# A change to a kernel

A Trainium2 kernel in raw Bass. Each change is traced through the code before it is run; then its result is given, and at the end why.

## The inputs

From the reference program:

~~~python
D_MODEL = 1024
BATCH = 1
SEQ = 512
DEPTH = 1
HEAD_DIM = 64
N_DIFF_HEADS = 4
DIFF_V_DIM = 2 * HEAD_DIM
N_SB_HEADS = 8
DIFF_QK_WIDTH = N_DIFF_HEADS * 2 * HEAD_DIM
DIFF_V_WIDTH = N_DIFF_HEADS * DIFF_V_DIM
SB_WIDTH = N_SB_HEADS * HEAD_DIM
MIX_WIDTH = DIFF_V_WIDTH + SB_WIDTH
QKV_WIDTH = 2 * DIFF_QK_WIDTH + DIFF_V_WIDTH + 3 * SB_WIDTH
QKV_SPLITS = (DIFF_QK_WIDTH, 2 * DIFF_QK_WIDTH, 2 * DIFF_QK_WIDTH + DIFF_V_WIDTH,
              2 * DIFF_QK_WIDTH + DIFF_V_WIDTH + SB_WIDTH,
              2 * DIFF_QK_WIDTH + DIFF_V_WIDTH + 2 * SB_WIDTH)
D_FF = 2816
CONV_WIDTH = 3
N_BUCKETS = 32
MAX_DISTANCE = 128
Q_BLOCK = 128
RMS_EPS = 1e-6
MIX_WIDTH_2 = D_MODEL
NSA_HEADS = MIX_WIDTH_2 // 2 // HEAD_DIM
NSA_KV_HEADS = 2
SWA_HEADS = MIX_WIDTH_2 // 2 // HEAD_DIM
SWA_KV_HEADS = 2
CMP_BLOCK = 32
CMP_STRIDE = 16
CMP_HIDDEN = 256
SEL_BLOCK = 64
SEL_TOPK = 16
SEL_Q_CHUNK = 64
NSA_WINDOW = 512
SWA_WINDOW = 128
BAND_BLOCK = 128
N_NSA_BRANCHES = 3
def setup_inputs(seed=0):
    out = dict(first_inputs(seed))
    for name, value in second_inputs(seed + 1).items():
        if name != "x":
            out[name + "_2"] = value
    return out
def setup_inputs(seed=0):
    import zlib
    import numpy as np
    out = dict(_drawn_inputs(seed))
    spreads = {}
    factors = {'lambda_q1': 3.721,
     'lambda_k1': 2.7,
     'lambda_q2': 64.0,
     'conv_b': 6.533,
     'cmp_k_pos_2': 27.021,
     'cmp_k_b1_2': 64.0,
     'cmp_v_b1_2': 21.551,
     'swa_sinks_2': 6.992}
    for name, (base, spread) in spreads.items():
        noise = np.random.default_rng([zlib.crc32(name.encode()), seed]).standard_normal(out[name].shape)
        drawn = base * np.exp(spread * noise) if base else spread * noise
        out[name] = jnp.asarray(drawn.astype(out[name].dtype))
    for name, factor in factors.items():
        out[name] = (out[name] * factor).astype(out[name].dtype)
    return out
~~~

## The kernel

This version passes the check below. Parts that the changes do not touch are left out, as marked.

~~~python
from contextlib import ExitStack
import math
import numpy as np
import concourse.bass as bass
from concourse import mybir
F32 = mybir.dt.float32
F32R = mybir.dt.float32r
I32 = mybir.dt.int32
ALU = mybir.AluOpType
ACT = mybir.ActivationFunctionType
AX_X = mybir.AxisListType.X
P = 128
T = 512
# ... lines 14 to 16 left out
HD = 64
# ... lines 18 to 20 left out
RING = 6
AHEAD = RING - 1
DEEP = 4
# ... lines 24 to 31 left out
NCMP = (T - CMP_BLOCK) // CMP_STRIDE + 1
# ... lines 33 to 79 left out
MIX_AT = {n: i for i, n in enumerate(("q0", "q1", "q2", "q3", "ks", "kw", "kc", "vc",
                                      "qb0", "qb1", "qb2", "qb3", "kb"))}
CMP_AT = {f"{n}{t}": 4 * s + t for s, n in enumerate(("cmp_k", "cmp_v")) for t in range(4)}
MIX_FIRST = ["ks", "kw", "q0", "q1"]
FILL2_TASKS = (["kc", "vc", "q2"] + [f"cmp_k{t}" for t in range(4)] + ["q3"]
               + [f"cmp_v{t}" for t in range(4)] + ["kb", "qb0", "qb1", "qb2", "qb3"])
# ... lines 86 to 119 left out
        at = d[large == b]
# ... lines 121 to 123 left out
def build(nc, weights, x_t, params, rows, table_t, bias_line, out_t):
    with ExitStack() as top:
# ... lines 126 to 140 left out
        ident = sb("ident", [P, P])
# ... lines 142 to 158 left out
        with ExitStack() as scope:
# ... lines 160 to 166 left out
            with ExitStack() as inner:
                K_f = sb("K_f", [P, 2, T], ctx=inner)
                QF = sb("QF", [P, 6, T], ctx=inner)
# ... lines 170 to 175 left out
            O = sb("O", [P, TB, D], ctx=scope)
# ... lines 177 to 185 left out
        W, WT = sq, tmp
# ... lines 187 to 196 left out
        HOME2 = {"ks": K_f[:, 0, :], "kw": K_f[:, 1, :], "kb": B_f[:, :], "kc": QF[:, 0, :], "vc": QF[:, 1, :]}
# ... lines 198 to 202 left out
        def cmp_PT(h):
            return scratch[:, bass.ts(h, P)]
# ... lines 205 to 207 left out
        PS = top.enter_context(nc.psum_tensor("PS", [P, 8, T], F32))
# ... lines 209 to 241 left out
        STAT = 6
# ... lines 243 to 338 left out
        def dve_norm(dve, n, wait=True):
# ... lines 340 to 343 left out
        def pe_first(pe, n, u0, units, late=0):
            for part in ([range(units - late), range(units - late, units)] if late else [range(units)]):
                pe.wait_ge(lo_done, u0 + part[-1] + 1)
                for k in range(KC):
                    pe.wait_ge(n.hi, k + 1)
                    c = n.order[k]
                    for j in part:
                        for w in (w_hi, w_lo):
                            pe.matmul(PS[:, j, :], w[:, (u0 + j) % RING, bass.ts(c, P)], H_hi[:, c, :],
                                      start=(k == 0 and w is w_hi), stop=False)
            for j in range(units):
                for k in range(KC):
# ... lines 356 to 358 left out
                    m = pe.matmul(PS[:, j, :], w_hi[:, (u0 + j) % RING, bass.ts(c, P)], H_lo[:, c, :],
# ... lines 360 to 381 left out
        def pe_chunk(pe, slot, bank, hi=H_hi, lo=H_lo):
            for k in range(KC):
                m = split_matmul(pe, PS[:, bank, :], slot, bass.ts(k, P), hi[:, k, :], lo[:, k, :],
                                 k == 0, k == KC - 1)
            m.then_inc(unit_done, 1)
        def pe_token_unit(pe, u, t, banks, width, free=None):
            for tb in range(TB):
                for kk in range(2):
# ... lines 390 to 392 left out
                    hh, hl = H_hi[:, k, bass.ts(tb, P)], H_lo[:, k, bass.ts(tb, P)]
# ... lines 394 to 407 left out
        def pool_lo(pool, u):
            slot = u % RING
            pool.wait_ge(hi_done, u + 1)
            for half in range(2):
                cols = bass.ts(half, T)
# ... lines 413 to 425 left out
        def pe_ffn(pe, inst, u_up, u_dn, norm):
# ... lines 427 to 434 left out
            for f in range(FC - 2):
# ... lines 436 to 438 left out
                for at, m in enumerate(FIRST_ORDER if f == 0 else range(KC)):
                    if f == 0 and at in (2, 4, 6):
                        pe.wait_ge(zs, z0 + 2 * FC - 6 + at)
                    mm = split_matmul(pe, PS[:, m, :], slot, bass.ts(m, P), A_hi[:, f % DEEP, :], A_lo[:, f % DEEP, :],
                                      f == 0, False)
                mm.then_inc(unit_done, 1)
            pe.wait_ge(lo_done, u_dn + FC)
            for m in LAST_ORDER[inst]:
                for f in (FC - 2, FC - 1):
                    if m == LAST_ORDER[inst][0]:
                        pe.wait_ge(a_lo_done, inst * FC + f + 1)
                    mm = split_matmul(pe, PS[:, m, :], (u_dn + f) % RING, bass.ts(m, P), A_hi[:, f % DEEP, :],
                                      A_lo[:, f % DEEP, :], False, f == FC - 1)
                mm.then_inc(y_done[inst], 1)
# ... lines 453 to 550 left out
            return HOME2[f"q{p}" if p < 4 else f"qb{p - 4}"]
        def half_map(q, k, m, i, k0, nk):
            rows = slice(m * HD, (m + 1) * HD)
            return q[rows, bass.ts(i, P)], k[rows, k0:k0 + nk]
        def pieces(nk):
            width = P if nk <= 2 * P else 2 * P
            return [slice(a, min(a + width, nk)) for a in range(0, nk, width)]
        def item(items, **what):
            items.append(Item(**what))
        items1, items2, groups1, groups2 = [], [], [], []
        for p, (kind, c) in enumerate(GROUPS1):
            q, k = chunk1(2 * p), chunk1(2 * p + 1)
            groups1.append(len(items1))
            for i in reversed(range(TB)) if p == 7 else range(TB):
                k0, nk, s0 = full(i)
                if kind == "diff":
                    item(items1, kind="diff", i=i, keys=(k0, nk), group=p,
                         maps=[half_map(q, k, m, i, k0, nk) for m in range(2)],
                         bias=strip[:, c, s0:s0 + nk],
                         v=[V[:, 0, kb, bass.ts(c, P)] for kb in range(nk // P)],
                         out=O[:, i, bass.ts(c, P)])
                else:
                    for m in range(2):
                        h = 2 * c + m
                        item(items1, kind="sb", i=i, keys=(k0, nk), group=p,
                             maps=[half_map(q, k, m, i, k0, nk)],
                             v=[V[:, 1, kb, bass.ts(h, HD)] for kb in range(nk // P)],
                             out=O[:, i, T + h * HD:T + (h + 1) * HD])
        for p in range(8):
            c, q = p % 4, queries2(p)
            groups2.append(len(items2))
            for i in range(TB):
                if p < 4:
                    k0, nk, s0 = full(i)
                    for branch in range(2):
                        k = HOME2[("ks", "kw")[branch]]
                        for g in range(2):
                            h = 4 * g + c
                            item(items2, kind="soft", i=i, keys=(k0, nk), group=p,
                                 maps=[half_map(q, k, g, i, k0, nk)],
                                 bias=strip[:, h, s0:s0 + nk],
                                 v=[V[:, 0, kb, branch * P + g * HD:branch * P + (g + 1) * HD] for kb in range(nk // P)],
                                 out=O[:, i, bass.ts(h, HD)], add=(branch == 1),
                                 gate=gates[:, i, 3 * h + 1 + branch:3 * h + 2 + branch], sink=None)
                else:
                    k0, nk = max(i - 1, 0) * P, min(i + 1, 2) * P
                    k = HOME2["kb"]
                    for g in range(2):
                        h = 4 * g + c
                        item(items2, kind="soft", i=i, keys=(k0, nk), group=p,
                             maps=[half_map(q, k, g, i, k0, nk)],
                             bias=swa_strip(h)[:, 256 - nk:256],
                             v=[V[:, 0, k0 // P + kb, 2 * P + g * HD:2 * P + (g + 1) * HD] for kb in range(nk // P)],
                             out=O[:, i, T + h * HD:T + (h + 1) * HD], add=False, gate=None,
                             sink=row[:, ROW_SINK + h:ROW_SINK + h + 1])
        for items in (items1, items2):
            pre, at = 0, 0
            for n, it in enumerate(items):
                it.n = n
                it.map0 = at
                at += len(it.maps)
                it.bank = [(it.map0 + m) % 3 for m in range(len(it.maps))]
                it.dv = it.out.shape[-1]
                it.st = stat[:, n % 4, :]
                pre += it.kind == "sb"
                it.pre = pre
                it.exps = n + 1 - pre
        class Attn:
            def __init__(self, name, items, groups, scale):
                self.name, self.items, self.groups, self.scale = name, items, groups, scale
                self.hooks = {"pe0": {}, "pe": {}, "act0": {}, "act": {}, "dve0": {}, "dve": {}, "pool": {}}
                self.qk_done = sem(f"{name}_qk_done")
                self.s_read = sem(f"{name}_s_read")
                self.pre_done = sem(f"{name}_pre_done")
                self.exp_done = sem(f"{name}_exp_done")
                self.comb = sem(f"{name}_comb")
                self.turned = sem(f"{name}_turned")
                self.wt_ready = sem(f"{name}_wt_ready")
                self.pv_done = sem(f"{name}_pv_done")
                self.o_done = sem(f"{name}_o_done")
# ... lines 631 to 637 stand in the diff
            if a is at1:
                eng.wait_ge(qk_evac[0], 2 * group + 2)
            else:
                names = [f"q{group}" if group < 4 else f"qb{group - 4}"]
                names += ["ks", "kw"] if group < 4 else ["kb"]
                eng.wait_ge(qk_evac[1], 1 + max(EVAC2.index(name) for name in names))
        def hook(a, engine, step, what):
            a.hooks[engine].setdefault(step, []).append(what)
        def dve_chunk(dve, ci):
            if ci >= 8:
                dve.wait_ge(at1.qk_done, groups1[ci // 2 - 3])
            wait_unit(dve, chunk_unit(ci))
            dve.scalar_tensor_tensor(out=chunk1(ci), in0=PS[:, CHUNK_BANK[ci], :], scalar=1.0 if ci % 2 else SCALE,
                                     in1=rstd[:, :], op0=ALU.mult, op1=ALU.mult).then_inc(qk_evac[0], 1)
        for ci in range(4, 16):
            at = filled(FILL1, 24 * (ci - 3)) + 1
            hook(at1, "dve0", at, lambda dve, ci=ci: dve_chunk(dve, ci))
            at = NEXT_LATE.get(ci, at + 1)
            hook(at1, "act", at, lambda act, ci=ci: act_next(act, chunk_unit(ci)))
            hook(at1, "pool", at, lambda pool, ci=ci: pool_lo(pool, chunk_unit(ci) + AHEAD))
        def dve_evac2(dve, name):
            u = fill2_unit(name) if name in FILL2_TASKS else U_MIX + MIX_FIRST.index(name)
            wait_unit(dve, u)
            dve.tensor_tensor(HOME2[name], PS[:, BANK2.get(name, 6), :], rstd[:, :], ALU.mult).then_inc(qk_evac[1], 1)
        for e, name in enumerate(FILL2_TASKS):
            at = filled(FILL2, fill2_steps(name)) + 1
            hook(at2, "act", at + 1, lambda act, u=U_FILL2 + e: act_next(act, u))
            hook(at2, "pool", at + 1, lambda pool, u=U_FILL2 + e: pool_lo(pool, u + AHEAD))
            if name in MIX_AT:
                hook(at2, "dve0", at, lambda dve, name=name: dve_evac2(dve, name))
        hook(at1, "pe0", 2, lambda pe: pe.wait_ge(v_ready[0], 2 * TB))
# ... lines 669 to 674 stand in the diff
                for _ in range(count):
                    next(fill, None)
            for n in range(len(items) + 3):
                f = per_item[n] if n < len(per_item) else 0
                early, late = f if isinstance(f, tuple) else (f - f // 2, f // 2)
                for what in a.hooks["pe0"].get(n, []):
                    what(pe)
                it = items[n] if n < len(items) else None
                if it is not None and n in a.groups:
                    wait_evac(pe, a, it.group)
                if it is not None and (it.kind == "diff" or n % 2 == 0):
                    pair = [it] if it.kind == "diff" else [it, items[n + 1]]
                    maps = [(x, m) for x in pair for m in range(len(x.maps))]
                    if it.map0 >= 2:
                        pe.wait_ge(a.s_read, it.map0 - 1)
                    for cols in pieces(it.nk):
                        last = cols.stop == it.nk
                        for x, m in maps:
                            q, k = x.maps[m]
                            mm = pe.matmul(PS[:, x.bank[m], cols], q, k[:, cols], start=True,
                                           stop=(not last or x.kind != "sb"))
                            if last and (x.kind == "soft" or m == 1):
                                mm.then_inc(a.qk_done, 1)
                    if it.kind == "sb":
                        for x, m in maps:
                            pe.matmul(PS[:, x.bank[0], x.nk - P:x.nk], ident_r[:, :], mask_r[:, :],
                                      start=False, stop=True).then_inc(a.qk_done, 1)
                run_fill(early)
                if 2 <= n < len(items) + 2:
                    it = items[n - 2]
                    if it.kind == "sb":
# ... lines 706 to 724 stand in the diff
                    what(pe)
        def act_attn(act, a, link, after):
            items = a.items
            for n in range(len(items) + 2):
                for what in a.hooks["act0"].get(n, []):
                    what(act)
                if n < len(items) and items[n].kind == "sb":
                    it = items[n]
                    if n >= 2 and items[n - 2].kind == "diff":
                        act.wait_ge(a.comb, items[n - 2].exps)
                    elif n >= 2:
                        act.wait_ge(a.s_read, items[n - 2].map0 + 1)
                    act.wait_ge(a.qk_done, n + 1)
                    z = LM(0, n)[:, 0:it.nk]
                    c = link(act.activation(z, PS[:, it.bank[0], 0:it.nk], ACT.Abs))
                    after(c)
                    c = link(act.activation(z, z, ACT.Exp, scale=-1.0))
                    after(c)
                    act.activation(z, z, ACT.Ln, bias=1.0).then_inc(a.pre_done, 1)
                if 1 <= n < len(items) + 1 and items[n - 1].kind != "sb":
                    it = items[n - 1]
                    if it.kind != "diff" and it.n >= 2:
                        act.wait_ge(a.turned, it.n - 1)
                    act.wait_ge(a.s_read, it.map0 + len(it.maps))
                    if it.kind == "diff":
                        for m in range(2):
                            z = LM(m, it.n)[:, 0:it.nk]
                            x = act.activation(z, z, ACT.Exp, bias=it.st[:, 2 + m:3 + m], scale=-1.0,
                                               accum_out=it.st[:, 4 + m:5 + m])
                        x.then_inc(a.exp_done, 1)
                    else:
                        if it.sink is not None:
                            act.activation(it.st[:, 5:6], it.sink, ACT.Exp, bias=it.st[:, 2:3], scale=-1.0)
                        act.activation(W[:, it.n % 2, 0:it.nk], LM(0, it.n)[:, 0:it.nk], ACT.Exp,
                                       bias=it.st[:, 2:3], scale=-1.0, accum_out=it.st[:, 4:5]).then_inc(a.exp_done, 1)
                if n >= 2:
                    it = items[n - 2]
# ... lines 762 to 768 stand in the diff
        def dve_attn(dve, a, link, after):
            items = a.items
            for n in range(len(items) + 4):
# ... lines 772 to 778 stand in the diff
                                                 op0=ALU.mult, op1=ALU.add).then_inc(a.o_done, 1)
                    elif it.kind != "sb":
                        dve.tensor_scalar(it.out, pv, it.st[:, 6:7], None, ALU.mult).then_inc(a.o_done, 1)
                    else:
                        dve.tensor_copy(it.out, pv).then_inc(a.o_done, 1)
                for what in a.hooks["dve0"].get(n, []):
                    what(dve)
                if n < len(items):
                    it = items[n]
                    dve.wait_ge(a.qk_done, n + 1)
                    if n >= 2 and items[n - 2].kind != "sb":
                        dve.wait_ge(a.exp_done, items[n - 2].exps)
                        dve.wait_ge(a.comb, items[n - 2].exps)
                    if n >= 4:
                        dve.wait_ge(a.o_done, n - 3)
                    S = PS[:, it.bank[0], 0:it.nk]
                    if it.kind == "sb":
                        dve.wait_ge(a.pre_done, it.pre)
                        u, z = LM(0, n)[:, 0:it.nk], LM(1, n)[:, 0:it.nk]
                        c = link(dve.scalar_tensor_tensor(out=u, in0=S, scalar=0.0, in1=u, op0=ALU.max, op1=ALU.add))
                        after(c)
                        c = link(dve.tensor_tensor_scan(z[:, ::-1], u[:, ::-1], S[:, ::-1], 0.0, ALU.add, ALU.max))
                        after(c)
                        if n >= 2:
                            dve.wait_ge(a.turned, n - 1)
                        dve.tensor_tensor(W[:, n % 2, 0:it.nk], S, z, ALU.subtract).then_inc(a.s_read, 1)
                    else:
                        for m in range(len(it.maps)):
                            dve.tensor_tensor_reduce(
                                out=LM(m, n)[:, 0:it.nk], in0=PS[:, it.bank[m], 0:it.nk], in1=it.bias,
                                scale=-a.scale, scalar=3e38 if it.sink is None else it.sink, op0=ALU.add, op1=ALU.min,
                                accum_out=it.st[:, 2 + m:3 + m]).then_inc(a.s_read, 1)
                if 1 <= n < len(items) + 1 and items[n - 1].kind != "sb":
                    it = items[n - 1]
                    dve.wait_ge(a.exp_done, it.exps)
                    if it.kind == "diff":
                        if it.n >= 2:
                            dve.wait_ge(a.turned, it.n - 1)
                        c = link(dve.reciprocal(it.st[:, 6:8], it.st[:, 4:6]))
                        after(c)
                        c = link(dve.tensor_scalar(it.st[:, 7:8], it.st[:, 7:8], small[:, 0:1], it.st[:, 4:5],
                                                   ALU.mult, ALU.mult))
                        after(c)
                        z0, z1 = LM(0, it.n)[:, 0:it.nk], LM(1, it.n)[:, 0:it.nk]
                        dve.scalar_tensor_tensor(out=W[:, it.n % 2, 0:it.nk], in0=z1, scalar=it.st[:, 7:8], in1=z0,
                                                 op0=ALU.mult, op1=ALU.add).then_inc(a.comb, 1)
                    else:
                        if it.sink is not None:
                            after(link(dve.tensor_scalar(it.st[:, 4:5], it.st[:, 4:5], it.st[:, 5:6], None, ALU.add)))
                        c = link(dve.reciprocal(it.st[:, 6:7], it.st[:, 4:5]))
                        after(c)
                        if it.gate is not None:
                            c = link(dve.tensor_scalar(it.st[:, 6:7], it.st[:, 6:7], it.gate, None, ALU.mult))
                            after(c)
                        dve.sem_inc(a.comb, 1)
                for what in a.hooks["dve"].get(n, []):
                    what(dve)
        o_ready = sem("o_ready")
        o_turned = [sem("o_turned1"), sem("o_turned2")]
        o_hi = [sem("o_hi1"), sem("o_hi2")]
        o_split = [sem("o_split1"), sem("o_split2")]
        def pe_turn1(pe, b, g):
            k, bank = TURN_ORDER[b][g], 7
            if b == 0:
                pe.wait_ge(o_ready, g + 1)
            elif g < 4:
                pe.wait_ge(cm["used"], TB)
            else:
                pe.wait_ge(at2.o_done, groups2[6] if g < 6 else len(items2))
            if g >= 1:
                pe.wait_ge(o_split[b], g)
            else:
                pe.wait_ge(qk_evac[b], 15 if b == 0 else len(EVAC2))
            for i in range(TB):
                mm = pe.transpose(PS[:, bank, bass.ts(i, P)], O[:, i, bass.ts(k, P)], ident[:, :])
                if i == TB - 1:
                    mm.then_inc(o_turned[b], 1)
                yield
        def turned(b, g):
            k = TURN_ORDER[b][g]
# ... lines 859 to 863 left out
            hi, lo = turned(b, g)
            dve.wait_ge(o_hi[b], g + 1)
            dve.tensor_tensor(lo, PS[:, 7, :], hi.bitcast(F32), ALU.subtract).then_inc(o_split[b], 1)
        def pe_wo1(pe, b, at, groups):
            u, j = (U_WO, U_WO2)[b] + at, WO_ORDER[at]
            for g in groups:
                hi, lo = turned(b, g)
                pe.wait_ge(o_split[b], g + 1)
                cols = bass.ts(TURN_ORDER[b][g], P)
                for x, (w, h) in enumerate(((w_hi, hi), (w_hi, lo), (w_lo, hi))):
                    mm = pe.matmul(PS[:, j, :], w[:, u % RING, cols], h, start=(g == 0 and x == 0),
                                   stop=(g == 7 and x == 2))
                    if g == 7 and x == 2:
                        mm.then_inc(unit_done, 1)
                    yield
        def pe_chunk_steps(pe, u, bank):
            pe.wait_ge(lo_done, u + 1)
            for k in range(KC):
                for x, (w, h) in enumerate(((w_hi, H_hi), (w_hi, H_lo), (w_lo, H_hi))):
                    mm = pe.matmul(PS[:, bank, :], w[:, u % RING, bass.ts(k, P)], h[:, k, :],
                                   start=(k == 0 and x == 0), stop=(k == KC - 1 and x == 2))
                    if k == KC - 1 and x == 2:
                        mm.then_inc(unit_done, 1)
                    yield
        def pe_wo_early(pe, b, a):
            yield from pe_turn1(pe, b, 0)
            for g in range(1, 6):
                yield from pe_turn1(pe, b, g)
                if g == 1:
                    pe.wait_ge(lo_done, (U_WO, U_WO2)[b] + 1)
                    pe.wait_ge(qk_evac[b], 16 if b == 0 else len(EVAC2))
                yield from pe_wo1(pe, b, 0, [g - 1])
            yield from pe_wo1(pe, b, 0, [5])
            pe.wait_ge(a.s_read, sum(len(it.maps) for it in a.items))
            for at in range(1, 3):
                pe.wait_ge(lo_done, (U_WO, U_WO2)[b] + at + 1)
                yield from pe_wo1(pe, b, at, range(6))
        def pe_fill1(pe):
            for ci in range(4, 16):
                pe.wait_ge(qk_evac[0], ci - 1)
                yield from pe_chunk_steps(pe, chunk_unit(ci), CHUNK_BANK[ci])
            yield from pe_wo_early(pe, 0, at1)
        def pe_mlp(pe, name):
            s, t = name[4] == "v", int(name[5])
            u = fill2_unit(name)
            if t == 0:
                pe.wait_ge(cm["kp_lo"], s + 1)
                if s == 1:
                    pe.wait_ge(cm["mlp"], 1)
                else:
                    pe.wait_ge(qk_evac[1], EVAC2.index("vc") + 1)
            pe.wait_ge(lo_done, u + 1)
            o = PS[0:2 * NCMP, 7, 0:CMP_HID]
            for j4 in range(4):
                j, cols = 4 * t + j4, slice(j4 * CMP_HID, (j4 + 1) * CMP_HID)
                pe.matmul(o, kp_hi[:, j, :], w_hi[:, u % RING, cols], start=(j == 0), stop=False)
                yield
                pe.matmul(o, kp_hi[:, j, :], w_lo[:, u % RING, cols], start=False, stop=False)
                yield
                mm = pe.matmul(o, kp_lo[:, j, :], w_hi[:, u % RING, cols], start=False, stop=(j == 15))
                if j4 == 3:
                    mm.then_inc(unit_done, 1)
                yield
        def pe_fill2(pe):
            for name in FILL2_TASKS:
                if name in CMP_AT:
                    yield from pe_mlp(pe, name)
                    continue
                if name == "kc":
                    pe.wait_ge(rcol_done, 2)
                elif name == "vc":
                    pe.wait_ge(v_ready[1], TB)
                else:
                    pe.wait_ge(qk_evac[1], EVAC2.index({"q2": "kc"}.get(name, EVAC2[EVAC2.index(name) - 1])) + 1)
                yield from pe_chunk_steps(pe, fill2_unit(name), BANK2.get(name, 6))
            yield from pe_wo_early(pe, 1, at2)
        def pe_wo_rest(pe, b, a):
            def run(steps):
                for _ in steps:
                    pass
# ... lines 944 to 950 stand in the diff
                for at in range(EARLY):
                    run(pe_wo1(pe, b, at, [g]))
# ... lines 953 to 959 stand in the diff
        head_sum = sem("head_sum")
        head_ln = sem("head_ln")
        head_root = sem("head_root")
        head_mul = sem("head_mul")
        gain_ready = sem("gain_ready")
        def head_group(p):
            heads = 1 if GROUPS1[p][0] == "diff" else 2
            k = TURN_ORDER[0][p]
            cols = O[:, :, bass.ts(k, P)]
            done = groups1[p + 1] if p < 7 else len(items1)
            return cols, heads, done
        def pool_head_square(p):
            def what(pool):
                cols, _, done = head_group(p)
                pool.wait_ge(at1.o_done, done)
                z = scratch[:, 0:T].rearrange("p (i d) -> p i d", i=TB)
                pool.tensor_tensor(z, cols, cols, ALU.mult).then_inc(head_sq, 1)
            return what
        def pool_head_scale(p):
            def what(pool):
                cols, heads, _ = head_group(p)
                pool.wait_ge(head_root, p + 1)
                if heads == 1:
                    x = cols
                    r = small[:, 24:24 + TB].unsqueeze(2).to_broadcast([P, TB, P])
                    g = row[:, ROW_SUB:ROW_SUB + P].unsqueeze(1).to_broadcast([P, TB, P])
                    pool.wait_ge(gain_ready, 1)
                    pool.tensor_tensor(x, x, r, ALU.mult).then_inc(head_mul, 1)
                    pool.wait_ge(head_mul, 2 * p + 1)
                    pool.tensor_tensor(x, x, g, ALU.mult).then_inc(head_mul, 1)
                    pool.wait_ge(head_mul, 2 * p + 2)
                else:
                    x = cols.rearrange("p i (h d) -> p i h d", h=2)
                    r = small[:, 24:24 + 2 * TB].rearrange("p (i h) -> p i h", h=2).unsqueeze(3).to_broadcast([P, TB, 2, HD])
                    g = row[:, ROW_SBN:ROW_SBN + HD].unsqueeze(1).unsqueeze(2).to_broadcast([P, TB, 2, HD])
                    pool.tensor_tensor(x, x, r, ALU.mult).then_inc(head_mul, 1)
                    pool.wait_ge(head_mul, 2 * p + 1)
                    pool.tensor_tensor(x, x, g, ALU.mult).then_inc(head_mul, 1)
                    pool.wait_ge(head_mul, 2 * p + 2)
                pool.sem_inc(o_ready, 1)
            return what
        def pool_attn(pool, a):
            for n in range(len(a.items) + 8):
                for what in a.hooks["pool"].get(n, []):
                    what(pool)
        def dve_head(p):
            def what(dve):
                _, heads, _ = head_group(p)
                dve.wait_ge(head_sq, p + 1)
                dve.tensor_reduce(small[:, 16:16 + heads * TB], scratch[:, 0:T].rearrange(
                    "p (n d) -> p n d", n=heads * TB), AX_X, ALU.add).then_inc(head_sum, 1)
            return what
        def act_head(p):
            def what(act):
                _, heads, _ = head_group(p)
                act.wait_ge(head_sum, p + 1)
                a, r = small[:, 16:16 + heads * TB], small[:, 24:24 + heads * TB]
                act.activation(r, a, ACT.Ln, bias=epsc[:, 0:1], scale=heads / P).then_inc(head_ln, 1)
                act.wait_ge(head_ln, p + 1)
                act.activation(r, r, ACT.Exp, scale=-0.5).then_inc(head_root, 1)
            return what
        for p in range(8):
            at = groups1[p + 1] if p < 7 else len(items1)
            hook(at1, "pool", at + 4, pool_head_square(p))
            hook(at1, "pool", at + 7, pool_head_scale(p))
        for p in range(7):
            at = groups1[p + 1] + 5
            hook(at1, "dve", at, dve_head(p))
            hook(at1, "act", min(at + 1, len(items1) + 1), act_head(p))
        for g in range(6):
            at = filled(FILL1, 24 * 12 + turn_steps(g)) + 1
            hook(at1, "act0", at, lambda act, g=g: act_turn1(act, 0, g))
            hook(at1, "dve0", at, lambda dve, g=g: dve_turn1(dve, 0, g))
        rcol_turned = sem("rcol_turned")
        rcol_done = sem("rcol_done")
        def pe_rcol(pe, n):
            pe.wait_ge(norm_inverse, n.passed)
            for tb in range(TB):
                mm = pe.transpose(PS[:, STAT, bass.ts(tb, P)], rstd[:, bass.ts(tb, P)], ident[:, :])
            mm.then_inc(rcol_turned, 1)
# ... lines 1040 to 1052 left out
        def pool_windows(s):
            def what(pool):
# ... lines 1055 to 1057 left out
                win = bass.AP(tensor=kpair.tensor, offset=kpair.offset,
# ... lines 1059 to 1078 left out
        def pe_hidden(pe):
            pe.wait_ge(cm["mlp"], 2)
            for s in range(2):
                for half in range(2):
                    at = s * CMP_HID + half * P
                    mm = pe.transpose(PS[:, 7, at:at + 2 * NCMP], hidden(s)[:, bass.ts(half, P)],
                                      ident[0:2 * NCMP, 0:2 * NCMP])
            mm.then_inc(cm["pre_t"], 1)
# ... lines 1087 to 1094 left out
        def pe_second(pe):
# ... lines 1096 to 1100 left out
            for i in range(4):
                for g in range(2):
                    for half in range(2):
                        mm = pe.matmul(PS[32 * i:32 * i + NCMP, 7, g * HD:(g + 1) * HD],
                                       hid[:, 1, half, g * NCMP:(g + 1) * NCMP], pc("w2_v", half * HD, HD),
                                       start=(half == 0), stop=(half == 1))
            mm.then_inc(cm["kv"], 1)
# ... lines 1108 to 1121 left out
        def pe_cmp_s(half):
            def what(pe):
# ... lines 1124 to 1126 left out
                for r in (2 * half, 2 * half + 1):
                    for i in range(TB):
                        mm = pe.matmul(PS[:, 7, bass.ts(4 * (r % 2) + i, 64)], QF[:, 2 + r, bass.ts(i, P)], kc2[:, :],
                                       start=True, stop=True)
                mm.then_inc(cm["s"], 1)
# ... lines 1132 to 1192 left out
        def pe_cmp_turn(g):
            def what(pe):
# ... lines 1195 to 1198 left out
                for r in range(4):
                    mm = pe.transpose(PS[:, 7, bass.ts(r, P)], cmp_L(g)[:, bass.ts(r, P)], ident[:, :])
                mm.then_inc(cm["t"], 1)
            return what
        def act_cmp_turn(g):
            def what(act):
                act.wait_ge(cm["t"], g + 1)
                act.activation(scratch[:, bass.ts(g, T)], PS[:, 7, :], ACT.Copy).then_inc(cm["pt"], 1)
            return what
        def pe_cmp_pv(pair):
            def what(pe):
# ... lines 1210 to 1212 left out
                for h in (2 * pair, 2 * pair + 1):
                    mm = pe.matmul(PS[:, 7, bass.ts(h % 2, 256)], cmp_PT(h), vc4[:, bass.ts(h // 4, 256)], start=True, stop=True)
                mm.then_inc(cm["pv"], 1)
            return what
        def dve_cmp_add(pair):
            def what(dve):
                dve.wait_ge(cm["pv"], pair + 1)
                o = O[:, :, bass.ts(pair, P)].rearrange("p i (h d) -> p h i d", h=2)
# ... lines 1221 to 1230 left out
        for s, at in ((0, filled(FILL2, fill2_steps("kc")) + 5), (1, filled(FILL2, fill2_steps("cmp_k3")) + 2)):
# ... lines 1232 to 1236 left out
        at = filled(FILL2, fill2_steps("cmp_v3")) + 2
# ... lines 1238 to 1296 left out
        def _(pool):
# ... lines 1298 to 1301 left out
            pool.memset(ident[:, :], 0.0).then_inc(const_done, 1)
# ... lines 1303 to 1305 left out
            pool.affine_select(out=ident[:, :], in_=ident[:, :], compare_op=ALU.not_equal, fill=1.0, base=0,
# ... lines 1307 to 1310 left out
            pool.tensor_copy(ident_r[:, :], ident[:, :]).then_inc(const_done, 1)
# ... lines 1312 to 1335 left out
            pool.affine_select(out=WT[:, 1, 0:256], in_=dist[:, 256:512], compare_op=ALU.is_ge, fill=FAR,
                               base=P, pattern=[[-1, 256]], channel_multiplier=1).then_inc(const_done, 1)
            pool.wait_ge(const_done, 13)
            pool.affine_select(out=WT[:, 1, 0:256], in_=WT[:, 1, 0:256], compare_op=ALU.is_gt, fill=FAR,
# ... lines 1340 to 1349 left out
        def _(act):
# ... lines 1351 to 1398 left out
            act.dma_start(strip[:, 0:N_DIFF, :], bass.AP(
# ... lines 1400 to 1474 left out
        def _(pe):
            pe.wait_ge(const_done, 1)
            pe_warm(pe, 13)
            def first_pass(k, left, right, first=False, last=False):
                for tb in range(TB):
                    m = pe.matmul(PS[:, tb, :], left[:, k, bass.ts(tb, P)], right[:, U_SV + k // 2, bass.ts(k % 2, T)],
# ... lines 1481 to 1546 left out
        def _(dve):
# ... lines 1548 to 1619 left out
            for h in range(4, N_NSA):
                link(dve.tensor_scalar(swa_strip(h), WT[:, 1, 0:256], slope(h), None, ALU.mult))
# ... lines 1622 to 1648 left out
def kernel(**inp):
# ... lines 1650 to 1667 left out
    dq, dk, dv, sq_, sk, sv = np.split(w, 6, axis=1)
# ... lines 1669 to 1672 left out
    kb, vb = np.split(kvb, 2, axis=1)
    mix_t = np.concatenate([pairs(qa), ks, kw, kc, vcr, pairs(qb), kb], axis=1)
    mix_n = np.concatenate([vs, vw, vb, ga], axis=1)
    weights = np.concatenate([
        chunks(qk), by_token(dv), by_token(sv), chunks(np.asarray(inp["w_o"][0])),
# ... lines 1678 to 1699 left out
    for name, a in arrays.items():
# ... lines 1701 to 1708 left out
~~~

## The check

Each version is built for the chip and then run in the instruction-level simulator with its race detector on. The run must end, and the outputs must be finite and agree with the reference within bounds. A version can fail by a data race, a semaphore race, a deadlock, NaN or inf, wrong values, a read of memory that it has not written, or a refusal by the build. The simulator fills memory that was never written with NaN and refuses most reads of bytes that still belong to an earlier tile.

## Change 1, to the kernel above

~~~diff
--- before.py
+++ after.py
@@ -631,7 +631,7 @@
         at1 = Attn("at1", items1, groups1, 1.0)
         at2 = Attn("at2", items2, groups2, SCALE)
         qk_evac = [sem("qk_evac1"), sem("qk_evac2")]
-        T_PS, PV_PS = 3, 5
+        ITEM_PS = 3
         cm = {k: sem("cm_" + k) for k in (
             "raw", "kp", "kp_hi", "kp_lo", "mlp", "pre_t", "hid", "kv", "kv_sb", "none", "blank", "z", "zz", "s", "l", "e", "p", "t", "pt", "pv", "used")}
         def wait_evac(eng, a, group):
@@ -669,6 +669,8 @@
         hook(at1, "dve0", groups1[1], lambda dve: dve.wait_ge(strips_done[0], 17))
         hook(at2, "pe0", 2, lambda pe: pe.wait_ge(v_ready[1], TB))
         v_ready = [sem("v_ready1"), sem("v_ready2")]
+        def item_bank(it):
+            return ITEM_PS + it.n % 3
         def pe_attn(pe, a, fill=None, per_item=()):
             items = a.items
             def run_fill(count):
@@ -706,19 +708,17 @@
                         pe.wait_ge(a.s_read, it.map0 + 1)
                     else:
                         pe.wait_ge(a.comb if it.kind == "diff" else a.exp_done, it.exps)
-                    if it.n >= 2:
-                        pe.wait_ge(a.wt_ready, it.n - 1)
+                    if it.n >= 3:
+                        pe.wait_ge(a.o_done, it.n - 2)
                     for kb in range(it.nk // P):
-                        mm = pe.transpose(PS[:, T_PS + it.n % 2, bass.ts(kb, P)], W[:, it.n % 2, bass.ts(kb, P)], ident[:, :])
+                        mm = pe.transpose(PS[:, item_bank(it), bass.ts(kb, P)], W[:, it.n % 2, bass.ts(kb, P)], ident[:, :])
                     mm.then_inc(a.turned, 1)
                 run_fill(late)
                 if n >= 3:
                     it = items[n - 3]
                     pe.wait_ge(a.wt_ready, it.n + 1)
-                    if it.n >= 1:
-                        pe.wait_ge(a.o_done, it.n)
                     for kb in range(it.nk // P):
-                        mm = pe.matmul(PS[:, PV_PS, 0:it.dv], WT[:, it.n % 2, bass.ts(kb, P)], it.v[kb],
+                        mm = pe.matmul(PS[:, item_bank(it), 0:it.dv], WT[:, it.n % 2, bass.ts(kb, P)], it.v[kb],
                                        start=(kb == 0), stop=(kb == it.nk // P - 1))
                     mm.then_inc(a.pv_done, 1)
                 for what in a.hooks["pe"].get(n, []):
@@ -762,7 +762,7 @@
                     act.wait_ge(a.turned, it.n + 1)
                     if it.n >= 2:
                         act.wait_ge(a.pv_done, it.n - 1)
-                    act.activation(WT[:, it.n % 2, 0:it.nk], PS[:, T_PS + it.n % 2, 0:it.nk],
+                    act.activation(WT[:, it.n % 2, 0:it.nk], PS[:, item_bank(it), 0:it.nk],
                                    ACT.Exp if it.kind == "sb" else ACT.Copy).then_inc(a.wt_ready, 1)
                 for what in a.hooks["act"].get(n, []):
                     what(act)
@@ -772,7 +772,7 @@
                 if n >= 4:
                     it = items[n - 4]
                     dve.wait_ge(a.pv_done, it.n + 1)
-                    pv = PS[:, PV_PS, 0:it.dv]
+                    pv = PS[:, item_bank(it), 0:it.dv]
                     if it.kind == "soft" and it.add:
                         dve.wait_ge(a.o_done, it.n)
                         dve.scalar_tensor_tensor(out=it.out, in0=pv, scalar=it.st[:, 6:7], in1=it.out,
@@ -944,7 +944,7 @@
             for at in range(3, EARLY):
                 pe.wait_ge(lo_done, (U_WO, U_WO2)[b] + at + 1)
                 if WO_ORDER[at] == 3:
-                    pe.wait_ge(a.wt_ready, len(a.items) - 1)
+                    pe.wait_ge(a.o_done, 1 + max(it.n for it in a.items if item_bank(it) == 3))
                 run(pe_wo1(pe, b, at, range(6)))
                 run(pe_turn1(pe, b, at + 3))
             for g in (6, 7):
@@ -953,7 +953,6 @@
             for at in range(EARLY, KC):
                 pe.wait_ge(lo_done, (U_WO, U_WO2)[b] + at + 1)
                 if at == EARLY:
-                    pe.wait_ge(a.wt_ready, len(a.items))
                     pe.wait_ge(a.o_done, len(a.items))
                 run(pe_wo1(pe, b, at, range(8)))
         head_sq = sem("head_sq")
~~~

### Trace

1. The hunks in order.
   - `T_PS, PV_PS = 3, 5` becomes `ITEM_PS = 3`.
   - A helper `item_bank(it)` returns `ITEM_PS + it.n % 3`, so banks 3, 4 and 5.
   - In `pe_attn`, the transposes go to the item's bank. Their wait `a.wt_ready, it.n - 1` becomes `a.o_done, it.n - 2`, from item 3 on. The PV matmuls go to the item's bank and lose the wait `a.o_done, it.n`.
   - `act_attn` reads the item's bank into `WT`.
   - `dve_attn` reads `pv` from the item's bank.
   - `pe_wo_rest`: the guard for output bank 3 becomes an `o_done` count, and the `wt_ready` wait at `at == EARLY` goes.

2. Names and operands. `item_bank` is defined before `pe_attn` and before any call of the other functions, all in `build`. Every printed use of `T_PS` and `PV_PS` is replaced. Bank widths are unchanged: transposes fill at most 512 fp32 columns, and PV fills 128 or 64. The engines are unchanged too: TensorE writes, while ScalarE and VectorE read.

3. Life of one bank, item 0 in bank 3.
   - PE step 2 transposes into bank 3 and `turned` becomes 1.
   - ScalarE waits `a.turned, it.n + 1` = 1, copies to `WT[:, 0]`, and `wt_ready` becomes 1.
   - PE step 3 waits `a.wt_ready, it.n + 1` = 1 and writes PV into columns 0:dv of bank 3.
   - VectorE step 4 waits `pv_done` 1 and reads `pv`; `o_done` becomes 1.
   - Item 3 uses bank 3 again at PE step 5 and waits `a.o_done, it.n - 2` = 1.

   PV overwrites transposed scores only after the reader has finished, so every handover in the bank has a semaphore attached to its producer.

4. Middle trip and first trips. Item 20 uses bank 3 + 2 = 5 and waits `o_done` 18, which means item 17, also in bank 5 (17 % 3 = 2). Items 0, 1 and 2 take banks 3, 4 and 5 without a wait. Does that expose an earlier user of those banks? Formerly bank 3 was first written at step 2, bank 4 at step 3 and bank 5 at step 3 by item 0's PV. Now the first writes fall at steps 2, 3 and 4, none earlier. The hooks at step 2 wait `v_ready[0]` for 8 and `v_ready[1]` for 4.

5. Is the removed `wt_ready` wait needed before the transposes? It kept item n's transposes off a bank ScalarE was still reading for item n-2. That item now sits in another bank. The previous reader of this bank is item n-3; its `o_done` follows its `pv_done`, which follows its `wt_ready`. `W` and `WT` are guarded separately. The writers of `W` wait on `turned`, and ScalarE's `WT` write waits `a.pv_done, it.n - 1`, which is item n-2 of the same slot. That question closes by the chain.

6. Is the removed PV wait on `o_done` needed? It protected the single bank 5 between items n-1 and n. Those are now in different banks, and item n's transposes already waited for item n-3 before its PV. By the Trainium skill, matmuls start and complete in program order, so the transposes into the bank precede the PV.

7. Accumulate bits. The Trainium skill's PSUM page says `start` on the first matmul clears bits for the whole bank and quadrants, and that later ones add where bits are set. Could mixing transposes and PV in one bank add stale scores? PV has `start=(kb == 0)`, so its first piece overwrites and clears, and later pieces add to the same columns. No second accumulating group shares the bank meanwhile. Transposes into bits left set were already happening in the old banks 3 and 4, where fp32 transposes set the bits and the next items' transposes landed on them with correct results. PV leaves the same kind of set bits, so nothing new arises.

8. Deadlock. PE step k+2 now waits on item k-3's `o_done`, produced at the start of VectorE step k+1. Does VectorE need anything from PE at step k+2 or later to reach that? VectorE step k needs `qk_done` k+1 (PE step k or earlier), `turned` k-1 (PE step k) and `exp_done` of items k-2 and k-1, whose ScalarE steps need no transposes beyond item k-2. Step k+1 opens with `pv_done` k-2, from PE step k. The old code waited on the same item's `o_done` at PE step k+1 before the PV of item k-2. So the new demand comes later than an old one and cannot add a cycle, hooks included.

9. Does the slack expose something the old PE waits ordered by accident? At PE step n the old loop had seen `o_done` n-3; the new one has seen n-4, so it slips by one item.
   - `pe_turn1` for b = 1 and g < 4 waits only `cm["used"]` and `qk_evac[1]`, yet reads `O` columns that groups 0 to 3 write (items 0 to 63). Where `cm["used"]` is raised is left out. At g = 0 PE also waits for all of `EVAC2`, with the last fill task ending after 9 × 24 + 8 × 12 = 312 fill steps.
   - Item 63's `o_done` is seen by PE at step 68 instead of 67. The items per step are left out, but queries of later groups are still being filled then: `qb3` is needed only from item 88. The turn comes after it. Suspicion not supported by the printed lines.
   - `it.st`, slot n % 4, is guarded by VectorE's own `a.o_done, n - 3`; for b = 0 the turn waits on `o_ready`.

10. Tail. `items1` holds 4 × 4 + 4 × 8 = 48 items and `items2` holds 4 × 16 + 4 × 8 = 96. In `at1` the last item in bank 3 is 45 (46 in bank 4, 47 in bank 5). The guard is 1 + 45 = 46, exactly its `o_done`. In `at2` it is item 93, so 94. VectorE reaches item 45 at step 49 of 52; its hooks for turns 6 and 7 are not in the loop (`range(6)`), and `dve_head` hooks end at 44 + 5 = 49. So no wait in the loop depends on `pe_wo_rest`.

11. Banks 4 and 5 at the tail. The old code freed bank 4 by `wt_ready` len and bank 5 by `o_done` len, both only at `at == EARLY`. The kept `a.o_done, len(a.items)` covers both, since the final `o_done` follows every `wt_ready`. `WO_ORDER` is left out, but the old guards already placed banks 4 and 5 at or after that point.

12. Weighing. No fault was found. The riskiest new access is the transpose of item n into a bank whose PV result of item n-3 VectorE may still be reading; `pe.wait_ge(a.o_done, it.n - 2)` closes it. The remaining doubt is a left-out line that leaned on the earlier `o_done` wait. The forecast is a pass.

Verdict before the run: it passes the check (chance of passing: 91 in 100).

### Result

The version passed the check. It also gave the right result on a Trainium2 chip.

## Why change 1 passed

A near version failed with a data race:

~~~text
PsumBankConflict: PSUM bank conflict (core 0): DVE READ(PS) and the earlier PE WRITE(PS) both use PSUM bank 5, partitions 0-31, and nothing orders them: the earlier instruction is PE instruction #363 and engine DVE is only synchronized with PE instructions through #347.
Prior Instruction I-4279 :  PE Matmult wait:S[at1_wt_ready]>=2 out=[dt.float32@PS_set+2816:[[4096, 128], [1, 64]]] in=[dt.float32@V_set+2112:[[4096, 128], [1, 64]], dt.float32@tmp_set+512:[[1024, 128], [1, 128]]] start_tensor_calc=True stop_tensor_calc=True tile_size=(128, 128) tile_position=(0, 0)  update:S[at1_pv_done]++1
[cut]
~~~

From that version to this one (the hunks that bear on the fault; 4 others are left out):

~~~diff
--- before.py
+++ after.py
@@ -670,7 +670,6 @@
         hook(at2, "pe0", 2, lambda pe: pe.wait_ge(v_ready[1], TB))
         v_ready = [sem("v_ready1"), sem("v_ready2")]
-        def pv_place(it):
-            at = (it.n % 2) * (T // 2)
-            return PS[:, PV_PS, at:at + it.dv]
+        def item_bank(it):
+            return ITEM_PS + it.n % 3
         def pe_attn(pe, a, fill=None, per_item=()):
             items = a.items
@@ -710,8 +709,8 @@
                     else:
                         pe.wait_ge(a.comb if it.kind == "diff" else a.exp_done, it.exps)
-                    if it.n >= 2:
-                        pe.wait_ge(a.wt_ready, it.n - 1)
+                    if it.n >= 3:
+                        pe.wait_ge(a.o_done, it.n - 2)
                     for kb in range(it.nk // P):
-                        mm = pe.transpose(PS[:, T_PS + it.n % 2, bass.ts(kb, P)], W[:, it.n % 2, bass.ts(kb, P)], ident[:, :])
+                        mm = pe.transpose(PS[:, item_bank(it), bass.ts(kb, P)], W[:, it.n % 2, bass.ts(kb, P)], ident[:, :])
                     mm.then_inc(a.turned, 1)
                 run_fill(late)
@@ -719,8 +718,6 @@
                     it = items[n - 3]
                     pe.wait_ge(a.wt_ready, it.n + 1)
-                    if it.n >= 2:
-                        pe.wait_ge(a.o_done, it.n - 1)
                     for kb in range(it.nk // P):
-                        mm = pe.matmul(pv_place(it), WT[:, it.n % 2, bass.ts(kb, P)], it.v[kb],
+                        mm = pe.matmul(PS[:, item_bank(it), 0:it.dv], WT[:, it.n % 2, bass.ts(kb, P)], it.v[kb],
                                        start=(kb == 0), stop=(kb == it.nk // P - 1))
                     mm.then_inc(a.pv_done, 1)
@@ -776,5 +773,5 @@
                     it = items[n - 4]
                     dve.wait_ge(a.pv_done, it.n + 1)
-                    pv = pv_place(it)
+                    pv = PS[:, item_bank(it), 0:it.dv]
                     if it.kind == "soft" and it.add:
                         dve.wait_ge(a.o_done, it.n)
~~~

Item n's transposes land in the bank whose PV result of item n-3 VectorE may still be reading. `pe.wait_ge(a.o_done, it.n - 2)` stands before those transposes. TensorE matmuls run in program order, so the same wait also covers the later PV into that bank. Within one item the bank passes by `turned`, `wt_ready`, `pv_done` and `o_done`, each raised by the instruction that finished its use.

The near version put PV of even and odd items in two halves of bank 5 (`at = (it.n % 2) * (T // 2)`) and waited only `a.o_done, it.n - 1`, from item 2 on. The blamed matmul waits `S[at1_wt_ready]>=2`, so it is item 1. Its output offset 2816 is 5 × 512 + 256, the odd half. The DVE read is likely item 0's `pv`; the message does not name its instruction. The halves are disjoint, but the rule, stated by the PSUM skill page and enforced by the message, goes by bank and quadrant.

Here items 0 and 1 use banks 3 and 4. Any two neighbours differ by `it.n % 3`, so PV of item n need not wait for the read of item n-1. The earlier kernel kept one bank safe by `pe.wait_ge(a.o_done, it.n)`.

The trace in hindsight. The forecast was right. Steps 3 to 6 decided it: the bank's handover chain and the three-item reuse distance. One sentence of step 9 is inexact: `pe_turn1` waits `qk_evac[1]` only at g = 0, and from g = 1 on it waits `o_split[b]` instead, so its "waits only" leaves out a wait; the conclusion does not change. Recounted: item 20 in bank 5 with `o_done` 18, 48 and 96 items, guards 46 and 94, 312 fill steps, and the slip from `o_done` n-3 to n-4 all hold. Step 9 rested partly on the left-out lines that raise `cm["used"]` and on the unprinted items per step. Step 11 leaned on the old guards for the left-out `WO_ORDER`. The pass settles these doubts for the checker, and the chip run gave the right result.

To carry over. When PSUM banks are rotated among items and per-item waits are dropped, check for each bank that its next TensorE write waits on the last read of its previous user. Compare whole banks and quadrants, since disjoint columns of one bank still conflict.
